# A change to a kernel

A Trainium2 kernel in Tile. Each change is traced through the code before it is run; then its result is given, and at the end why.

## The inputs

From the reference program:

~~~python
D_MODEL = 1024
BATCH = 1
SEQ = 256
DEPTH = 2
GRID_W = 64
CTX_LEN = 256
N_EVEN = (DEPTH + 1) // 2
N_ODD = DEPTH // 2
EPS = 1e-6
ROPE_BASE = 10000.0
CHUNK = 128
Q_BLOCK = 128
RET_HEADS = 8
RET_DK = 64
RET_DV = 64
RET_WIDTH = RET_HEADS * RET_DV
SSD_HEADS = 8
SSD_HEADDIM = 64
SSD_INNER = SSD_HEADS * SSD_HEADDIM
SSD_GROUPS = 2
SSD_STATE = 128
SSD_CONV = 5
CONV_CH = SSD_INNER + 2 * SSD_GROUPS * SSD_STATE
IN0_SPLITS = [RET_WIDTH, 2 * RET_WIDTH, 3 * RET_WIDTH, 4 * RET_WIDTH, 4 * RET_WIDTH + SSD_INNER, 4 * RET_WIDTH + SSD_INNER + CONV_CH]
IN0_WIDTH = 4 * RET_WIDTH + SSD_INNER + CONV_CH + 2 * SSD_HEADS
MIX0_WIDTH = RET_WIDTH + SSD_INNER
MLA_HEADS = 16
QK_NOPE = 64
QK_ROPE = 32
V_HEAD = 64
KV_RANK = 256
Q_RANK = 768
IN1_WIDTH = Q_RANK + KV_RANK + QK_ROPE
MLA_WIDTH = MLA_HEADS * V_HEAD
_FF_CEIL = -(-8 * D_MODEL // 3)
D_FF = -(-_FF_CEIL // 256) * 256
kernel_name = 'hybrid_retention_ssd_mla_prefix_dit'
~~~

The reference program's inputs, by name, type and shape:

~~~text
x: float32 [1, 256, 1024]
c: float32 [1, 1024]
ctx: float32 [1, 256, 1024]
c_ctx: float32 [1024]
w_ada: float32 [2, 1024, 6144]
b_ada: float32 [2, 6144]
w_ffn_gate: float32 [2, 1024, 2816]
w_ffn_up: float32 [2, 1024, 2816]
w_ffn_down: float32 [2, 2816, 1024]
ret_ssd_w_in: float32 [1, 1024, 3600]
ssd_conv_w: float32 [1, 5, 1024]
ssd_conv_b: float32 [1, 1024]
ssd_dt_bias: float32 [1, 2, 8]
ssd_a_log: float32 [1, 2, 8]
ssd_d: float32 [1, 8]
ssd_norm_w: float32 [1, 512]
ret_decay_logit: float32 [1, 2, 8]
ret_gn_w: float32 [1, 512]
ret_ssd_w_out: float32 [1, 1024, 1024]
mla_w_in: float32 [1, 1024, 1056]
mla_q_norm_w: float32 [1, 768]
mla_w_uq: float32 [1, 768, 1536]
mla_kv_norm_w: float32 [1, 256]
mla_w_ukv: float32 [1, 256, 2048]
mla_w_out: float32 [1, 1024, 1024]
final_norm_w: float32 [1024]
~~~

## The kernel

This version passes the check below. Parts that the changes do not touch are left out, as marked.

~~~python
from contextlib import ExitStack
from collections import deque
import numpy as np
import concourse.bass as bass
import concourse.tile as tile
from concourse import mybir
from concourse._compat import with_exitstack
F32 = mybir.dt.float32
F32R = mybir.dt.float32r
I32 = mybir.dt.int32
AF = mybir.ActivationFunctionType
ALU = mybir.AluOpType
AX = mybir.AxisListType
PSUM = bass.MemoryType.PSUM
EPS = 1e-6
NHEAP = 75
LA = 4
LD = 2
PVD = 2
F1 = 3
FA, RK = (1, 3, 5, 7), 3
ADA, ADB, FB = (2,), (2,), (1, 3, 4, 5, 7)
NGP = 5
F2 = 4
MS = {mybir.EngineType.PE}
NRAW = 4
CTX = (0, 256)
LAT = (256, 512)
PC, PBA, PCW, PCB, PGN, PSN, PD, PDT, PAL, PDL, PQN, PKN, PFN = 0, 16, 112, 152, 160, 164, 168, 172, 188, 204, 220, 226, 228
PID, PS2, PS8 = 236, 364, 366
NPRM = 374
CPM, CPR, CEB, CLO = 0, 128, 256, 258
NCST = 386
MAGIC = 0x5F3759DF
class Feed:
    def __init__(self, nc, rawp, tile):
        self.nc, self.rawp, self.tile = nc, rawp, tile
        self.loads, self.units = [], []
        self.raw, self.parts = {}, {}
        self.nl = self.ns = self.nu = 0
        self.last = {}
    def add(self, ap, parts):
        li, c = len(self.loads), 0
        self.loads.append((ap, sum(parts)))
        for n in parts:
            self.last[li] = len(self.units)
            self.units.append((li, c, n))
            c += n
    def load_to(self, li):
        while self.nl <= min(li, len(self.loads) - 1):
            ap, n = self.loads[self.nl]
            t = self.rawp.tile([128, 2112], F32, tag="raw", name="raw")
            self.nc.sync.dma_start(out=t[:, 0:n], in_=ap)
            self.raw[self.nl] = t
            self.nl += 1
    def split_to(self, u, eng=None):
        while self.ns <= min(u, len(self.units) - 1):
            li, c0, n = self.units[self.ns]
            self.load_to(li + LD - 1)
            src = self.raw[li][:, c0:c0 + n]
            hi, lo = self.tile("wh", F32R), self.tile("wl", F32R)
            self.nc.scalar.copy(hi[:, 0:n], src)
            (eng or self.nc.vector).tensor_tensor(lo[:, 0:n], src, hi[:, 0:n].bitcast(F32), op=ALU.subtract)
            self.parts[self.ns] = (hi, lo)
            if self.last[li] == self.ns:
                del self.raw[li]
                self.load_to(li + LD)
            self.ns += 1
    def get(self, la):
        u = self.nu
        self.nu += 1
        self.split_to(u + la)
        return self.parts.pop(u)
@with_exitstack
def hybrid_kernel(ctx, tc, xin, prm_in, cst_in, ph_in, wad0, wadr, wad, wv, win0, win, wo0, wgu, wdn, wi1, wukv, wuq, wo1, out, dbg=None):
    nc = tc.nc
    PE, DVE, ACT, POOL = nc.tensor, nc.vector, nc.scalar, nc.gpsimd
    dbg = dbg or {}
    CSE, GSE, MSE, AFE = DVE, DVE, POOL, DVE
    cpool = ctx.enter_context(tc.tile_pool(name="cpool", bufs=1))
    small = ctx.enter_context(tc.tile_pool(name="small", bufs=24))
    rawp = ctx.enter_context(tc.tile_pool(name="rawp", bufs=NRAW))
    heap = ctx.enter_context(tc.tile_pool(name="heap", bufs=NHEAP))
    dram = ctx.enter_context(tc.tile_pool(name="dram", bufs=1, space=bass.MemoryType.DRAM))
    psp = ctx.enter_context(tc.tile_pool(name="psp", bufs=8, space=PSUM))
    def T(nm, dt=F32):
        return heap.tile([128, 528], dt, tag="t", name=nm)[:, 0:512]
    def B(nm):
        return psp.tile([128, 512], F32, tag="b", name=nm)
    def S(nm, n=96, dt=F32):
        return small.tile([128, 96], dt, tag="s", name=nm)[:, 0:n]
    def dump(name, src, rows=128):
        if name in dbg:
            nc.sync.dma_start(out=dbg[name], in_=src)
    prm = cpool.tile([128, NPRM], F32, tag="prm", name="prm")
    cst = cpool.tile([128, NCST], F32, tag="cst", name="cst")
    ones = cpool.tile([128, 128], F32, tag="ones", name="ones")
    ident = prm[:, PID:PID + 128]
    feed = Feed(nc, rawp, lambda nm, dt: heap.tile([128, 528], dt, tag="t", name=nm))
    K8 = [512, 512]
# ... lines 101 to 108 left out
    def add_ffn(i):
        for half in range(2):
            for m in range(11):
                feed.add(wgu[i, half * 11 + m], K8 * 2)
            for m in range(8):
                feed.add(wdn[i, half * 8 + m], [512, 512, 384])
# ... lines 115 to 124 left out
    add_ffn(1)
    def split(x, nm, cols=(0, 512)):
        c0, c1 = cols
        hi, lo = T(nm + "h", F32R), T(nm + "l", F32R)
        ACT.copy(hi[:, c0:c1], x[:, c0:c1])
        DVE.tensor_tensor(lo[:, c0:c1], x[:, c0:c1], hi[:, c0:c1].bitcast(F32), op=ALU.subtract)
        return hi, lo
    def mm3(ps, wh, wl, xh, xl, first, last):
        PE.matmul(ps, wh, xh, start=first, stop=False)
        PE.matmul(ps, wh, xl, start=False, stop=False)
        PE.matmul(ps, wl, xh, start=False, stop=last)
    def gemm(x, nk, cols=(0, 512), mid=None):
        c0, c1 = cols
        ps = B("g")
        for k in range(nk):
            if k % 4 == 0:
                wh, wl = feed.get(LA)
            xh, xl = x[k]
            w = slice((k % 4) * 128, (k % 4 + 1) * 128)
            mm3(ps[:, c0:c1], wh[:, w], wl[:, w], xh[:, c0:c1], xl[:, c0:c1], k == 0, k == nk - 1)
            if mid:
                mid(k)
        return ps
    def gemm_group(x, nk, n_t, cols=(0, 512), on_k=None):
        cols = cols if isinstance(cols, list) else [cols] * n_t
        w = [[feed.get(0) for _ in range((nk + 3) // 4)] for _ in range(n_t)]
        pss = [B("g") for _ in range(n_t)]
        for k in range(nk):
# ... lines 153 to 158 left out
            for n, ps in enumerate(pss):
                c0, c1 = cols[n]
                wh, wl = w[n][k // 4]
                mm3(ps[:, c0:c1], wh[:, s], wl[:, s], xh[:, c0:c1], xl[:, c0:c1], k == 0, k == nk - 1)
        return pss
    def rsqrt(x, n):
        i = S("ri", n, I32)
        DVE.tensor_scalar(out=i, in0=x.bitcast(I32), scalar1=1, scalar2=None, op0=ALU.logical_shift_right)
        r = S("rj", n, I32)
        DVE.tensor_scalar(out=r, in0=i, scalar1=-1, scalar2=MAGIC, op0=ALU.mult, op1=ALU.add)
        r = r.bitcast(F32)
        for a, b, c in ((0.5, None, -1.5), (0.375 ** 0.5, -1.25 / 0.375 ** 0.5, 1.875)):
            t, r2 = S("rt", n), S("rr", n)
            DVE.scalar_tensor_tensor(out=t, in0=r, scalar=a if b else -a, in1=r, op0=ALU.mult, op1=ALU.mult)
            DVE.tensor_tensor(t, t, x, op=ALU.mult)
            if b:
                DVE.scalar_tensor_tensor(out=t, in0=t, scalar=b, in1=t, op0=ALU.add, op1=ALU.mult)
            DVE.scalar_tensor_tensor(out=r2, in0=t, scalar=abs(c), in1=r, op0=ALU.add, op1=ALU.mult)
            r = r2
        return r
    def softplus(x, n):
        na, e, d, s, z, t, m = (S("sp%d" % i, n) for i in range(7))
        DVE.scalar_tensor_tensor(out=na, in0=x, scalar=-1.0, in1=x, op0=ALU.mult, op1=ALU.min)
        ACT.activation(e, na, AF.Exp)
        DVE.tensor_scalar(out=d, in0=e, scalar1=2.0, scalar2=None, op0=ALU.add)
        DVE.reciprocal(d, d)
        DVE.tensor_tensor(s, e, d, op=ALU.mult)
        DVE.tensor_tensor(z, s, s, op=ALU.mult)
        DVE.tensor_scalar(out=t, in0=z, scalar1=1.0 / 15, scalar2=None, op0=ALU.mult)
        for c in (13, 11, 9, 7, 5, 3):
            DVE.scalar_tensor_tensor(out=t, in0=t, scalar=1.0 / c, in1=z, op0=ALU.add, op1=ALU.mult)
        DVE.scalar_tensor_tensor(out=t, in0=t, scalar=1.0, in1=s, op0=ALU.add, op1=ALU.mult)
        DVE.tensor_scalar(out=m, in0=x, scalar1=0.0, scalar2=None, op0=ALU.max)
        r = S("spr", n)
        DVE.scalar_tensor_tensor(out=r, in0=t, scalar=2.0, in1=m, op0=ALU.mult, op1=ALU.add)
        return r
    def bcast_rows(r, nch):
        ps = B("rb")
        for c in range(nch):
            PE.matmul(ps[:, c * 128:(c + 1) * 128], r[:, c:c + 1].to_broadcast([128, 128]), ident, start=True, stop=True)
        return ps
    def rstd(sumsqs, chunks, n):
        ps = B("st")
        nch = len(chunks)
        ms = None
        for i, q in enumerate(sumsqs):
            o = i * nch
            for j, c in enumerate(chunks):
                PE.matmul(ps[:, o + j:o + j + 1], q[:, c * 128:(c + 1) * 128], ones[:, 0:1], start=True, stop=True)
            m = S("ms", nch)
            if ms is None:
                DVE.tensor_scalar(out=m, in0=ps[:, o:o + nch], scalar1=1.0 / n, scalar2=EPS, op0=ALU.mult, op1=ALU.add)
            else:
                DVE.scalar_tensor_tensor(out=m, in0=ps[:, o:o + nch], scalar=1.0 / n, in1=ms, op0=ALU.mult, op1=ALU.add)
            ms = m
        return bcast_rows(rsqrt(ms, nch), nch)
    class SumSq:
        def __init__(self, cols):
            self.cols, self.acc = cols, []
        def add(self, x, last=False):
            c0, c1 = self.cols
            q = T("sq")
            ACT.activation(q[:, c0:c1], x[:, c0:c1], AF.Square)
            if last or not self.acc:
                self.acc.append(q)
            else:
                POOL.tensor_tensor(self.acc[0][:, c0:c1], self.acc[0][:, c0:c1], q[:, c0:c1], op=ALU.add)
    mod = [cpool.tile([128, 48, 2], F32, tag="mod%d" % l, name="mod%d" % l) for l in range(2)]
    badj = cpool.tile([128, 2, 48], F32, tag="badj", name="badj")
    csil = cpool.tile([128, 8, 32], F32, tag="csil", name="csil")
    piece_in, piece_ps = {}, {}
    def piece_load(k):
        piece_in[k] = [T("pc") for _ in range(4)]
        for g in range(4):
            nc.sync.dma_start(out=piece_in[k][g], in_=wad0[k, g])
    def piece_mm(k):
        t = piece_in.pop(k)
        ps = piece_ps[k] = B("ad")
        for i in range(2):
            for g in range(4):
                PE.matmul(ps[32 * g:32 * g + 32, 0:256], csil[:, 2 * g + i, :], t[g][:, i * 256:i * 256 + 256], start=(i == 0), stop=(i == 1), tile_position=(0, 32 * g))
    def piece_sel(k):
        ev = T("adev")
        ACT.copy(ev[:, 0:256], piece_ps.pop(k)[:, 0:256])
        p2 = B("ad2")
        for b in range(2):
            PE.matmul(p2[:, 2 * b:2 * b + 2], ev[:, b * 128:(b + 1) * 128], prm[:, PS2:PS2 + 2], start=True, stop=True)
        m = mod[0][:, 0:16, :].rearrange("p (s k) r -> p s k r", s=2)[:, :, k, :]
        bb = badj[:, 0, 0:16].rearrange("p (s k) -> p s k", s=2)[:, :, k:k + 1]
        DVE.tensor_tensor(m, p2[:, 0:4].rearrange("p (s r) -> p s r", s=2), bb.to_broadcast([128, 2, 2]), op=ALU.add)
    ada_src = [(0, 1), (0, 2), (1, 0), (1, 1), (1, 2)]
    ada_raw = deque()
    ada_next = [0]
    def ada_load(n=1):
        for _ in range(n):
            i = ada_next[0]
            if i >= 40:
                return
            if i < 16 or i >= 32:
                r = rawp.tile([128, 2112], F32, tag="raw", name="ar")
                nc.sync.dma_start(out=r[:, 0:2048], in_=wadr[i // 8 % 4 if i < 32 else 2, i % 8])
                t = [r[:, g * 512:(g + 1) * 512] for g in range(4)]
            else:
                t = [T("ar") for _ in range(4)]
                for g in range(4):
                    nc.sync.dma_start(out=t[g], in_=wad[i // 8 - 2, i % 8, g])
            ada_raw.append(t)
            ada_next[0] += 1
    def ada_gen(i, ahead=1):
        l, s = ada_src[i]
        ps = B("ad")
        for kt in range(8):
            if not ada_raw:
                ada_load()
            t = ada_raw.popleft()
            for g in range(4):
                PE.matmul(ps[32 * g:32 * g + 32, :], csil[:, kt, :], t[g], start=(kt == 0), stop=(kt == 7), tile_position=(0, 32 * g))
            if ahead and (ada_next[0] < 16 or ada_next[0] >= 32):
                ada_load()
            if kt < 7:
                yield
        ev = T("adev")
        ACT.copy(ev, ps)
        yield
        p2 = B("ad2")
        for b in range(4):
            PE.matmul(p2[:, 8 * b:8 * b + 8], ev[:, b * 128:(b + 1) * 128], prm[:, PS8:PS8 + 8], start=True, stop=True)
        o = s * 16
        DVE.tensor_tensor(
            mod[l][:, o:o + 16, :].rearrange("p (g b) r -> p b g r", g=4),
            p2[:, 0:32].rearrange("p (b g r) -> p b g r", b=4, g=4),
            badj[:, l, o:o + 16].rearrange("p (g b) -> p b g", g=4).unsqueeze(3).to_broadcast([128, 4, 4, 2]), op=ALU.add)
        yield
    ada_done = [0]
    def ada_all():
        for i in range(5):
            yield from ada_gen(i)
            ada_done[0] = i + 1
    ada_it = ada_all()
    def ada_step(n=1):
        for _ in range(n):
            next(ada_it, None)
    def ada_until(i):
        while ada_done[0] < i:
            if next(ada_it, "end") == "end":
                break
    def modulate(h, rb, l, shift, scale, parts, x):
        c0, c1 = parts[0][0], parts[-1][1]
        def on_k(k):
            u, a, hi, lo = T("nu"), T("na"), T("xh", F32R), T("xl", F32R)
            DVE.tensor_tensor(u[:, c0:c1], h[k][:, c0:c1], rb[:, 0:c1 - c0], op=ALU.mult)
            for p, q, r in parts:
                sc, sh = mod[l][:, scale * 8 + k, r:r + 1], mod[l][:, shift * 8 + k, r:r + 1]
                ACT.activation(hi[:, p:q], u[:, p:q], AF.Identity, bias=sh, scale=sc)
                DVE.tensor_scalar(out=a[:, p:q], in0=u[:, p:q], scalar1=sc, scalar2=sh, op0=ALU.mult, op1=ALU.add)
            DVE.tensor_tensor(lo[:, c0:c1], a[:, c0:c1], hi[:, c0:c1].bitcast(F32), op=ALU.subtract)
            x.append((hi, lo))
        return on_k
    BOTH = [(0, 256, 1), (256, 512, 0)]
    LATP = [(256, 512, 0)]
    nc.sync.dma_start(out=prm, in_=prm_in)
    h = []
    for k in range(8):
        t = T("h")
        nc.sync.dma_start(out=t, in_=xin[k])
        h.append(t)
    piece_load(0)
    feed.load_to(0)
    piece_load(1)
    DVE.memset(ones, 1.0)
    DVE.memset(csil, 0.0)
    cc = prm[:, PC:PC + 16]
    th = S("th", 16)
    ACT.activation(th, cc, AF.Tanh, scale=0.5)
    DVE.tensor_scalar(out=th, in0=th, scalar1=0.5, scalar2=0.5, op0=ALU.mult, op1=ALU.add)
    DVE.tensor_tensor(csil[:, :, 0:2], th.rearrange("p (k r) -> p k r", r=2), cc.rearrange("p (k r) -> p k r", r=2), op=ALU.mult)
    DVE.tensor_copy(badj, prm[:, PBA:PBA + 96].rearrange("p (l c) -> p l c", l=2))
    for o in (8, 32):
        DVE.tensor_scalar(out=badj[:, :, o:o + 8], in0=badj[:, :, o:o + 8], scalar1=1.0, scalar2=None, op0=ALU.add)
    with tc.manual_schedule(engines=MS):
        sps = [B("st") for _ in range(4)]
        acc = [None, None]
        NS = 2
        for k in range(8):
# ... lines 343 to 348 left out
            if k >= NS:
                if acc[e] is None:
                    acc[e] = q
                else:
                    (POOL, DVE)[e].tensor_tensor(acc[e], acc[e], q, op=ALU.add)
            if k < NS or k >= 6:
                q = q if k < NS else acc[e]
                for c in range(4):
                    PE.matmul(sps[c][:, 0:1], q[:, c * 128:(c + 1) * 128], ones[:, 0:1], start=(k == 0), stop=(k == 7))
        ms = S("ms", 4)
        for c in range(4):
            DVE.tensor_scalar(out=ms[:, c:c + 1], in0=sps[c][:, 0:1], scalar1=1.0 / 1024, scalar2=EPS, op0=ALU.mult, op1=ALU.add)
        sps = q = acc = None
        piece_mm(0)
        r = rsqrt(ms, 4)
        feed.split_to(1, POOL)
        rb = bcast_rows(r, 4)
        piece_sel(0)
        rs = T("rs")
        ACT.copy(rs, rb)
        DVE.tensor_tensor(h[0], h[0], rb, op=ALU.mult)
        rb = None
        for k in range(1, 8):
            POOL.tensor_tensor(h[k], h[k], rs, op=ALU.mult)
    x0 = []
    def on_k(k):
        a, hi, lo = T("na"), T("xh", F32R), T("xl", F32R)
        for p, q, r in BOTH:
            sc, sh = mod[0][:, 8 + k, r:r + 1], mod[0][:, k, r:r + 1]
            ACT.activation(hi[:, p:q], h[k][:, p:q], AF.Identity, bias=sh, scale=sc)
            DVE.tensor_scalar(out=a[:, p:q], in0=h[k][:, p:q], scalar1=sc, scalar2=sh, op0=ALU.mult, op1=ALU.add)
        DVE.tensor_tensor(lo, a, hi.bitcast(F32), op=ALU.subtract)
        x0.append((hi, lo))
    gps = [B("g") for _ in range(6)]
    def group_mm(k):
        xh, xl = x0[k]
        w = [feed.get(2) for _ in range(2)]
        for n, ps in enumerate(gps):
            wh, wl = w[n // 3]
            sl = slice((n % 3) * 128, (n % 3 + 1) * 128)
            mm3(ps, wh[:, sl], wl[:, sl], xh, xl, k == 0, k == 7)
# ... lines 390 to 408 left out
    for n in range(6):
        t = T("xr")
        ACT.copy(t, gps[n])
        xr.append(t)
    gps = None
    la_r = cpool.tile([128, 16], F32, tag="lar", name="la_r")
    nd = S("nd", 16)
    DVE.tensor_scalar(out=nd, in0=prm[:, PDL:PDL + 16], scalar1=-1.0, scalar2=None, op0=ALU.mult)
    spd = softplus(nd, 16)
    DVE.tensor_scalar(out=la_r, in0=spd, scalar1=-1.0, scalar2=None, op0=ALU.mult)
    na = cpool.tile([128, 16], F32, tag="na", name="na")
    ACT.activation(na, prm[:, PAL:PAL + 16], AF.Exp)
    DVE.tensor_scalar(out=na, in0=na, scalar1=-1.0, scalar2=None, op0=ALU.mult)
    def silu(u, eng):
        t = T("th")
        ACT.activation(t, u, AF.Tanh)
        if eng is DVE:
            DVE.scalar_tensor_tensor(out=u, in0=t, scalar=1.0, in1=u, op0=ALU.add, op1=ALU.mult)
        else:
            ACT.activation(t, t, AF.Copy, bias=1.0)
            eng.tensor_tensor(u, u, t, op=ALU.mult)
    chalf = cpool.tile([128, 48], F32, tag="chalf", name="chalf")
    DVE.tensor_scalar(out=chalf, in0=prm[:, PCW:PCW + 48], scalar1=0.5, scalar2=None, op0=ALU.mult)
    def conv(m, src, eng=None):
        eng = eng or DVE
        acc = T("cv")
        w = lambda d: chalf[:, 5 * m + d:5 * m + d + 1]
        ACT.activation(acc, src, AF.Identity, bias=chalf[:, 40 + m:41 + m], scale=w(2))
        a3 = acc.rearrange("p (s t) -> p s t", s=2)
        p3 = src.rearrange("p (s t) -> p s t", s=2)
        for d in (0, 1, 3, 4):
            o = d - 2
            lo, hi = max(0, -o), 256 - max(0, o)
            eng.scalar_tensor_tensor(out=a3[:, :, lo:hi], in0=p3[:, :, lo + o:hi + o], scalar=w(d), in1=a3[:, :, lo:hi], op0=ALU.mult, op1=ALU.add)
        return acc
    vc = [T("vc") for _ in range(4)]
    dtr = S("dtr", 64).rearrange("p (c n) -> p c n", c=4)
    wvp = [feed.get(0) for _ in range(8)]
    xbc = []
    for c in range(4):
        vps = [B("v") for _ in range(2)]
# ... lines 450 to 458 left out
        if c == 3:
            feed.split_to(feed.nu - 1 + LA)
        xbc.append(conv(c, xr[c]))
        for hf in range(2):
            ps = vps[hf]
# ... lines 464 to 467 left out
            DVE.tensor_tensor(vc[c][:, hf * 256:(hf + 1) * 256].rearrange("p (n d) -> p n d", n=4), v3,
                              sm.unsqueeze(2).to_broadcast([128, 4, 64]), op=ALU.add)
            DVE.tensor_tensor(dtr[:, c, hf * 8:hf * 8 + 8], ps[:, 256:264], prm[:, PDT + hf * 8:PDT + hf * 8 + 8], op=ALU.add)
    wvp = vps = ps = None
    for c in range(4):
        dump("vc%d" % c, vc[c])
    dump("x0h", x0[0][0].bitcast(F32))
    tri = T("tri")
    nc.sync.dma_start(out=tri, in_=ph_in[0])
    spt = softplus(dtr.rearrange("p c n -> p (c n)"), 64)
    dt = cpool.tile([128, 4, 16], F32, tag="dt", name="dt")
    DVE.tensor_copy(dt, spt.rearrange("p (c n) -> p c n", c=4))
    la = cpool.tile([128, 4, 16], F32, tag="la", name="la")
    DVE.tensor_tensor(la, dt, na.unsqueeze(1).to_broadcast([128, 4, 16]), op=ALU.mult)
    ddt = cpool.tile([128, 4, 8], F32, tag="ddt", name="ddt")
    DVE.tensor_tensor(ddt, dt[:, :, 0:8], dt[:, :, 8:16], op=ALU.subtract)
    cum = cpool.tile([128, 4, 16], F32, tag="cum", name="cum")
    tot = cpool.tile([128, 4, 16], F32, tag="tot", name="tot")
    wj = cpool.tile([128, 4, 16], F32, tag="wj", name="wj")
    etot = cpool.tile([128, 4, 16], F32, tag="etot", name="etot")
    cumd = dram.tile([24, 512], F32, tag="cumd", name="cumd")
    wfar = cpool.tile([128, 16], F32, tag="wfar", name="wfar")
    def ssd_decays():
# ... lines 491 to 501 left out
        for d in range(2):
            DVE.tensor_copy(cum[:, :, 8 * d:8 * d + 8], p[:, 64 * d:64 * d + 64].rearrange("p (c n) -> p c n", c=4)[:, :, 8 * d:8 * d + 8])
            ACT.copy(cumr[32 * d:32 * d + 8, :], pr[32 * d:32 * d + 8, :])
            nc.sync.dma_start(out=cumd[8 * d:8 * d + 8, :], in_=cumr[32 * d:32 * d + 8, :])
        cx = T("cx")
        ACT.copy(cx[0:8, 0:128], cumr[0:8, 256:384])
        DVE.tensor_scalar(out=cx[0:8, 128:256], in0=cumr[0:8, 384:512], scalar1=cumr[0:8, 383:384], scalar2=None, op0=ALU.add)
        DVE.tensor_scalar(out=cx[32:40, 256:384], in0=cumr[32:40, 256:384], scalar1=cumr[32:40, 384:385], scalar2=None, op0=ALU.add)
        ACT.copy(cx[32:40, 384:512], cumr[32:40, 384:512])
        nc.sync.dma_start(out=cumd[16:24, 0:256], in_=cx[0:8, 0:256])
        nc.sync.dma_start(out=cumd[16:24, 256:512], in_=cx[32:40, 256:512])
        DVE.tensor_copy(tot, p[:, 128:192].rearrange("p (c n) -> p c n", c=4))
        DVE.tensor_tensor(wj, tot, cum, op=ALU.subtract)
        ACT.activation(wj, wj, AF.Exp)
        DVE.tensor_tensor(wj, wj, dt, op=ALU.mult)
# ... lines 517 to 521 left out
    for m in range(4, 8):
        if m < 6:
            xbc.append(conv(m, xr[m]))
        else:
            ps = gemm(x0, 8)
            xr = None
            xbc.append(conv(m, ps))
            ada_step()
    ssd_decays()
    tri = ps = None
    for m in (4, 6, 5, 7, 0, 1, 2, 3):
        silu(xbc[m], CSE)
    for m in range(8):
        dump("xbc%d" % m, xbc[m])
    dump("dt", dt.rearrange("p c n -> p (c n)"))
    dump("cum", cum.rearrange("p c n -> p (c n)"))
    xst = []
    def xs_transpose():
        for c in range(4):
            ps = B("tp")
            for m in range(4):
                PE.transpose(ps[:, m * 128:(m + 1) * 128], xbc[m][:, c * 128:(c + 1) * 128], ident)
            t = T("xst")
            ACT.copy(t, ps)
            xst.append(t)
            yield
    yssd = []
    xm = [None] * 8
    zg, yret = {}, {}
    ysp = [None]
    def ssd_scores(g):
        bm, cm = xbc[4 + g], xbc[6 + g]
        res = []
        for parts in (((0, 0, 512),), ((1, 0, 512),), ((2, 256, 512), (3, 256, 512))):
            ps = B("sc")
            o = 0
            for j, i0, i1 in parts:
                PE.matmul(ps[:, o:o + i1 - i0], bm[:, j * 128:(j + 1) * 128], cm[:, i0:i1], start=True, stop=True)
                o += i1 - i0
            t = T("sc")
            ACT.copy(t, ps)
            res.append(t)
        xbc[4 + g] = xbc[6 + g] = None
        return res
    bcs = {}
    def bc_load(hd):
        for d in range(3):
            bcs[hd, d] = T("bc")
            nc.sync.dma_start(out=bcs[hd, d], in_=cumd[8 * d + hd:8 * d + hd + 1, :].to_broadcast([128, 512]))
    def ssd_mask(hd, sc):
        if hd < 7:
            bc_load(hd + 1)
        u = [bcs.pop((hd, d)) for d in range(3)]
        M, sel = T("M"), T("sel")
        v4 = lambda t: t.rearrange("p (c i) -> p c i", c=4)
        v22 = lambda t: t.rearrange("p (a b i) -> p a b i", a=2, b=2)
        POOL.tensor_tensor(v4(M), v4(u[0]), cum[:, :, hd:hd + 1].to_broadcast([128, 4, 128]), op=ALU.subtract)
        for c in range(4):
            cc = slice(c * 128, (c + 1) * 128)
            DVE.scalar_tensor_tensor(out=M[:, cc], in0=u[1][:, cc], scalar=cum[:, c, 8 + hd:9 + hd], in1=M[:, cc], op0=ALU.subtract, op1=ALU.min)
            ACT.activation(sel[:, cc], cst[:, CLO:CLO + 128], AF.Identity, bias=dt[:, c, 8 + hd:9 + hd], scale=ddt[:, c, hd:hd + 1])
        ACT.activation(M, M, AF.Exp)
        MSE.tensor_tensor(M, M, sel, op=ALU.mult)
        two = sel
        ACT.activation(u[2], u[2], AF.Exp)
        ACT.activation(v22(u[0])[:, :, 1, :], v22(u[0])[:, :, 1, :], AF.Exp)
        ACT.activation(v22(u[1])[:, :, 0, :], v22(u[1])[:, :, 0, :], AF.Exp)
        far = ((wfar[:, hd:hd + 1], wj[:, 0, 8 + hd:9 + hd]), (wj[:, 1, hd:hd + 1], wfar[:, 8 + hd:9 + hd]))
        blk = lambda t, c: t[:, c * 128:(c + 1) * 128]
        a0 = T("a0")
        w = lambda d, j: wj[:, j, 8 * d + hd:8 * d + hd + 1]
        DVE.tensor_tensor(blk(a0, 0), blk(sc[0], 0), blk(M, 0), op=ALU.mult)
        DVE.tensor_tensor(blk(M, 1), blk(sc[1], 1), blk(M, 1), op=ALU.mult)
        m2 = M.rearrange("p (c i) -> p c i", c=4)[:, 2:4]
        DVE.tensor_tensor(m2, sc[2].rearrange("p (c i) -> p c i", c=4)[:, 0:4:3], m2, op=ALU.mult)
        DVE.scalar_tensor_tensor(out=blk(a0, 1), in0=blk(sc[0], 1), scalar=w(0, 0), in1=blk(u[0], 1), op0=ALU.mult, op1=ALU.mult)
        DVE.scalar_tensor_tensor(out=blk(u[1], 0), in0=blk(sc[1], 0), scalar=w(1, 1), in1=blk(u[1], 0), op0=ALU.mult, op1=ALU.mult)
        DVE.scalar_tensor_tensor(out=blk(u[0], 3), in0=blk(sc[2], 1), scalar=w(0, 2), in1=blk(u[0], 3), op0=ALU.mult, op1=ALU.mult)
        DVE.scalar_tensor_tensor(out=blk(u[1], 2), in0=blk(sc[2], 2), scalar=w(1, 3), in1=blk(u[1], 2), op0=ALU.mult, op1=ALU.mult)
        for j in range(2):
            tw = two[:, 256 * j:256 * j + 256]
            ACT.activation(tw, u[2][:, 0:256], AF.Copy, scale=far[j][0])
            DVE.scalar_tensor_tensor(out=tw, in0=u[2][:, 256:512], scalar=far[j][1], in1=tw, op0=ALU.mult, op1=ALU.add)
            AFE.tensor_tensor(tw if j else a0[:, 256:512], sc[j][:, 256:512], tw, op=ALU.mult)
        return ((0, 0, a0), (1, 128, blk(M, 1)), (1, 0, blk(u[1], 0)), (1, 256, two[:, 256:512]),
                (2, 256, blk(M, 2)), (2, 384, blk(u[0], 3)), (3, 384, blk(M, 3)), (3, 256, blk(u[1], 2)))
    def pv(ps, hds, v, a):
        for q in range(8):
            for n, hd in enumerate(hds):
                j, i0, m = a[n][q]
                PE.matmul(ps[64 * n:64 * n + 64, i0:i0 + m.shape[1]], v[j][:, hd * 64:hd * 64 + 64], m,
                          start=(q == 0), stop=(q == 7), tile_position=(0, 64 * n))
    def ssd_gen():
        bc_load(0)
        sc = ssd_scores(0)
        yield
        yield from xs_transpose()
        a = {}
        def heads(p):
            ps = B("ys")
            pv(ps, (2 * p, 2 * p + 1), xst, (a.pop(2 * p), a.pop(2 * p + 1)))
            y = xbc[p]
            DVE.scalar_tensor_tensor(out=y, in0=xbc[p], scalar=prm[:, PD + p:PD + p + 1], in1=ps, op0=ALU.mult, op1=ALU.add)
            yssd.append(y)
        for hd in range(8):
            if hd == 4:
                sc = ssd_scores(1)
            a[hd] = ssd_mask(hd, sc)
            yield
            if hd % 2 == PVD % 2 and hd >= PVD:
                heads(len(yssd))
                yield
        for p in range(len(yssd), 4):
            heads(p)
            yield
        xst.clear()
    raw = {}
    def rope(ps, scale):
        t = T("qk")
        ACT.activation(t, ps, AF.Copy, scale=scale)
        return t
    def rope2(t):
        tl = t[:, 256:512]
        ps = B("pm")
        PE.matmul(ps[:, 0:256], cst[:, CPR:CPR + 128], tl, start=True, stop=True)
        r = T("rt")
        DVE.tensor_tensor(r[:, 0:256], ps[:, 0:256], rop[:, 256:512], op=ALU.mult)
        POOL.tensor_tensor(tl, tl, rop[:, 0:256], op=ALU.mult)
        DVE.tensor_tensor(tl, tl, r[:, 0:256], op=ALU.add)
    H2 = (slice(0, 64), slice(64, 128))
    def lay(p):
        t = raw.pop(("k", p))
        ks = [T("ks", F32R) for _ in range(2)]
        for n in range(2):
            a, b = H2[n], H2[1 - n]
            ACT.copy(ks[n][a, :], t[a, :])
            DVE.tensor_tensor(ks[n][b, :], t[a, :], ks[n][a, :].bitcast(F32), op=ALU.subtract)
        t = raw.pop(("q", p))
        qd = [T("qd", F32R) for _ in range(2)]
        ql = T("ql", F32R)
        for n in range(2):
            a, b = H2[n], H2[1 - n]
            ACT.copy(qd[n][a, :], t[a, :])
            ACT.copy(qd[n][b, :], t[a, :])
            DVE.tensor_tensor(ql[a, :], t[a, :], qd[n][a, :].bitcast(F32), op=ALU.subtract)
        return ks, qd, ql
    def ret_masks(hd):
        f, b = T("mf"), T("mb")
        ACT.activation(f, efc, AF.Exp, scale=la_r[:, hd:hd + 1])
        ACT.activation(b, ebc, AF.Exp, scale=la_r[:, 8 + hd:9 + hd])
        POOL.affine_select(out=f[:, 0:128], in_=f[:, 0:128], compare_op=ALU.is_ge, fill=0.0, base=0, pattern=[[1, 128]], channel_multiplier=-1)
        POOL.affine_select(out=b[:, 128:256], in_=b[:, 128:256], compare_op=ALU.is_gt, fill=0.0, base=0, pattern=[[-1, 128]], channel_multiplier=1)
        f2 = f.rearrange("p (a b i) -> p a b i", a=2, b=2)
        b2 = b.rearrange("p (a b i) -> p a b i", a=2, b=2)
        POOL.tensor_tensor(f2[:, :, 0, :], f2[:, :, 0, :], b2[:, :, 1, :], op=ALU.add)
        POOL.tensor_tensor(f[:, 384:512], f[:, 384:512], b[:, 0:128], op=ALU.add)
        POOL.tensor_tensor(b[:, 256:384], b[:, 256:384], f[:, 128:256], op=ALU.add)
        POOL.tensor_copy(b2[:, :, 1, :], f2[:, :, 0, :])
        return f, b
    def ret_gen():
        for p in range(4):
            mk = [ret_masks(2 * p), ret_masks(2 * p + 1)]
            yield
            ks, qd, ql = lay(p)
            yield
            yps = B("yr")
            def scores(j):
                i0 = 0 if j < 2 else 256
                w = 512 - i0
                am = []
                for n in range(2):
                    ps = B("rs")
                    s = slice(j * 128, (j + 1) * 128)
                    PE.matmul(ps[:, 0:w], ks[n][:, s], qd[n][:, i0:512], start=True, stop=False)
                    PE.matmul(ps[:, 0:w], ks[n][H2[n], s], ql[H2[n], i0:512], start=False, stop=True)
                    f, b = mk[n]
                    a = T("ra")
                    DVE.tensor_tensor(a[:, 0:w], ps[:, 0:w], (f, b, f, b)[j][:, 0:w], op=ALU.mult)
                    am.append(a)
                return am
            am = scores(0)
            for j in range(4):
                i0 = 0 if j < 2 else 256
                w = 512 - i0
                nx = scores(j + 1) if j < 3 else None
                for n in range(2):
                    hd = 2 * p + n
                    PE.matmul(yps[H2[n], i0:512], vc[j][:, hd * 64:hd * 64 + 64], am[n][:, 0:w], start=(j == 0), stop=(j == 3), tile_position=(0, 64 * n))
                am = nx
                yield
            y, q = T("yr"), T("yq")
            ACT.copy(y, yps)
            ACT.activation(q, yps, AF.Square)
            ks = qd = ql = mk = yps = am = nx = f = b = None
            yield
            ps = B("gn")
            for c in range(4):
                PE.matmul(ps[:, 2 * c:2 * c + 2], q[:, c * 128:(c + 1) * 128], cst[:, CEB:CEB + 2], start=True, stop=True)
            ms = S("ms", 8)
            DVE.tensor_scalar(out=ms, in0=ps[:, 0:8], scalar1=1.0 / 64, scalar2=EPS, op0=ALU.mult, op1=ALU.add)
            r = rsqrt(ms, 8)
            re = T("re")
            DVE.tensor_copy(re.rearrange("p (n d) -> p n d", n=8), r.unsqueeze(2).to_broadcast([128, 8, 64]))
            q = ps = None
            yield
            rb = B("rb")
            for c in range(4):
                PE.matmul(rb[:, c * 128:(c + 1) * 128], re[:, c * 128:(c + 1) * 128], ident, start=True, stop=True)
            DVE.scalar_tensor_tensor(out=y, in0=y, scalar=prm[:, PGN + p:PGN + p + 1], in1=rb, op0=ALU.mult, op1=ALU.mult)
            yret[p] = y
            y = re = rb = None
            yield
    side = deque([ssd_gen(), ret_gen()])
    def fill(n, left=0):
        while n > 0 and len(side) > left:
            try:
                next(side[0])
                n -= 1
            except StopIteration:
                side.popleft()
    todo = []
    def roped():
        key, p, t = todo.pop()
        rope2(t)
        raw[key, p] = t
    def midA(k):
        if k in FA:
            fill(1, 1)
        if k == RK and todo:
            roped()
        if k in ADA:
            ada_step()
    def midB(k):
        if k in FB:
            fill(1)
        if k in ADB:
            ada_step()
    def gate():
        ps = gemm(x0, 8, mid=midB)
        t = T("zg")
        ACT.activation(t, ps, AF.Copy, scale=0.5)
        silu(t, GSE)
        return t
    rop = T("rop")
    nc.sync.dma_start(out=rop, in_=ph_in[1])
    for p in range(4):
        for key, scale in (("q", 1.0), ("k", 0.125)):
            t = rope(gemm(x0, 8, mid=midA), scale)
            todo.append((key, p, t))
    fill(1000, 1)
    efc, ebc = T("ef"), T("eb")
    nc.sync.dma_start(out=efc, in_=ph_in[2])
    nc.sync.dma_start(out=ebc, in_=ph_in[3])
    def gated():
        for p in list(zg):
            if p in yret:
                y = yret.pop(p)
                DVE.tensor_tensor(y, y, zg.pop(p), op=ALU.mult)
                xm[4 + p] = split(y, "m")
    roped()
    rop = None
    sss = SumSq((0, 512))
    for m in range(8):
        t = gate()
        if m < 4:
            DVE.tensor_tensor(yssd[m], yssd[m], t, op=ALU.mult)
            sss.add(yssd[m], last=(m == 3))
        else:
            zg[m - 4] = t
        if m == 4:
            rs = rstd(sss.acc, [0, 1, 2, 3], 512)
            for p in range(4):
                DVE.scalar_tensor_tensor(out=yssd[p], in0=yssd[p], scalar=prm[:, PSN + p:PSN + p + 1], in1=rs, op0=ALU.mult, op1=ALU.mult)
                xm[p] = split(yssd[p], "m")
                yssd[p] = xbc[p] = None
            rs = sss = None
        t = None
        gated()
    x0 = t = None
    h = []
    for k in range(8):
        t = T("h")
        nc.sync.dma_start(out=t, in_=xin[k])
        h.append(t)
    t = None
    def residual(k, ps, l, gate, parts):
        for a, b, r in parts:
            DVE.scalar_tensor_tensor(out=h[k][:, a:b], in0=ps[:, a:b], scalar=mod[l][:, gate * 8 + k, r:r + 1], in1=h[k][:, a:b], op0=ALU.mult, op1=ALU.add)
    def project(x, l, gate, parts, tick=lambda: None, NG=4, on_k=None):
        cols = (parts[0][0], parts[-1][1])
        ss = SumSq(cols)
        k = 0
        pss = gemm_group(x, 8, NG, cols, on_k=on_k)
        for k in range(8):
            ps = pss[k] if k < NG else gemm(x, 8, cols)
            residual(k, ps, l, gate, parts)
            ss.add(h[k], last=(k == 7))
            tick()
        return ss
    def ffn(l, ss, parts, started=lambda: None, tick=lambda: None):
        cols = (parts[0][0], parts[-1][1])
        c0, c1 = cols
        chunks = list(range(c0 // 128, c1 // 128))
        rb = rstd(ss.acc, chunks, 1024)
        x = []
        on_k = modulate(h, rb, l, 3, 4, parts, x)
        so = SumSq(cols)
        for half in range(2):
            hid = []
            pre = None
            for m in range(11):
                if half == 0 and m < 2:
                    if m == 0:
                        pre = gemm_group(x, 8, 4, cols, on_k=on_k)
# ... lines 836 to 842 left out
                DVE.tensor_tensor(sg[:, c0:c1], sg[:, c0:c1], pu[:, c0:c1], op=ALU.mult)
                hid.append(split(sg, "hd", cols))
                if half == 0 and m == 1:
                    started()
            if half == 1:
                x = None
            for k in range(8):
                ps = gemm(hid, 11, cols)
                residual(k, ps, l, 5, parts)
                if half == 1:
                    so.add(h[k], last=(k == 7))
                if half == 1:
                    tick()
            hid = None
        return so
    def tail(k):
        if k == 3:
            fill(1000)
            gated()
            ada_until(1)
    ss = project(xm, 0, 2, BOTH, tick=ada_load, NG=NGP, on_k=tail)
    xm = vc = xst = xbc = zg = yssd = None
    efc = ebc = rop = None
    dump("h1", h[1])
    ada_until(2)
    ss = ffn(0, ss, BOTH, started=lambda: ada_until(3), tick=ada_load)
    dump("h2", h[1])
    rb = rstd(ss.acc, [0, 1, 2, 3], 1024)
    x1 = []
    on_k = modulate(h, rb, 1, 0, 1, BOTH, x1)
    mla = T("mla")
    nc.sync.dma_start(out=mla, in_=ph_in[4])
    mC, mS = mla[:, 0:256], mla[:, 256:512]
    pss = gemm_group(x1, 8, 7, cols=[(0, 512)] * 3 + [LAT] * 4, on_k=on_k)
    ada_until(4)
    ckv = []
    for m in range(2):
# ... lines 880 to 882 left out
        ACT.activation(q, pss[m], AF.Square)
        ckv.append((t, q))
    kpe = T("kpe")
    ACT.copy(kpe, pss[2])
    def rope_mla(t, o):
        ps = B("pm")
        tl = t[:, o:o + 256]
        PE.matmul(ps[:, 0:256], cst[:, CPM:CPM + 128], tl, start=True, stop=True)
        r = T("rr")
        DVE.tensor_tensor(r[:, 0:256], ps[:, 0:256], mS, op=ALU.mult)
        DVE.tensor_tensor(tl, tl, mC, op=ALU.mult)
        DVE.tensor_tensor(tl, tl, r[:, 0:256], op=ALU.add)
    rope_mla(kpe, 256)
    cq = []
    ssq = SumSq(LAT)
    xkv = []
    for m in range(6):
        ps = pss[3 + m] if m < 4 else gemm(x1, 8, LAT)
        t = T("cq")
        ACT.copy(t[:, 256:512], ps[:, 256:512])
        ssq.add(ps, last=(m == 5))
        cq.append(t)
        if m == 3:
            pss = None
            rb = rstd([q for _, q in ckv], [0, 1, 2, 3], 256)
            for n, (t, _) in enumerate(ckv):
                DVE.scalar_tensor_tensor(out=t, in0=t, scalar=prm[:, PKN + n:PKN + n + 1], in1=rb, op0=ALU.mult, op1=ALU.mult)
                xkv.append(split(t, "kv"))
            rb = ckv = None
    x1 = None
    SC = float(96.0 ** -0.5)
    R96 = slice(0, 96)
    xq, xo = [], []
    kH, kL, qH, qL, va = {}, {}, {}, {}, {}
    kpeh, kpel = split(kpe, "kpe")
    def dmar(o, i):
        nc.sync.dma_start(out=o.bitcast(F32), in_=i.bitcast(F32))
    def place_k(p, ps):
        for n in range(2):
            kH[2 * p + n], kL[2 * p + n] = T("kH", F32R), T("kL", F32R)
            hi, lo, s = kH[2 * p + n], kL[2 * p + n], ps[H2[n], :]
            ACT.copy(hi[0:64, :], s)
            DVE.tensor_tensor(lo[0:64, :], s, hi[0:64, :].bitcast(F32), op=ALU.subtract)
            dmar(hi[64:96, :], kpeh[0:32, :])
            dmar(lo[64:96, :], kpel[0:32, :])
    def place_v(c, u, ps):
        v = T("va")
        ACT.copy(v, ps)
        va[c, u] = v
    def place_q(p, ps):
        qH[p], qL[p] = T("qH", F32R), T("qL", F32R)
        for n in range(2):
            o = slice(256 * n, 256 * n + 256)
            s = ps[H2[n], 256:512]
            ACT.copy(qH[p][0:64, o], s)
            DVE.tensor_tensor(qL[p][0:64, o], s, qH[p][0:64, o].bitcast(F32), op=ALU.subtract)
            g = (2 * p + n) % 4
            dmar(qH[p][64:96, o], qpe[p // 2][0][32 * g:32 * g + 32, 0:256])
            dmar(qL[p][64:96, o], qpe[p // 2][1][32 * g:32 * g + 32, 0:256])
    qpe = {}
    def half_steps(u):
        w = [feed.get(0) for _ in range(4)]
        for m in range(4):
# ... lines 946 to 951 left out
            if m % 2:
                yield
        for c in range(4):
            ps = B("va")
# ... lines 956 to 978 left out
    def scores(hd):
        p, o = hd // 2, (hd % 2) * 256
        P = []
# ... lines 982 to 994 left out
    def turn(P, pt):
        for qt in range(2):
            ps = B("tp")
            for c in range(4):
                PE.transpose(ps[:, c * 128:(c + 1) * 128], P[qt][:, c * 128:(c + 1) * 128], ident)
            o = pt.rearrange("p (c q) -> p c q", c=4)[:, :, qt * 128:(qt + 1) * 128]
            (ACT.copy if qt == 0 else DVE.tensor_copy)(o, ps.rearrange("p (c q) -> p c q", c=4))
    def attend(p, pt):
        ps = B("ya")
        for c in range(4):
            for n in range(2):
                hd = 2 * p + n
                PE.matmul(ps[H2[n], 0:256], va[c, hd // 8][:, (hd % 8) * 64:(hd % 8) * 64 + 64], pt[:, n * 1024 + c * 256:n * 1024 + c * 256 + 256],
                          start=(c == 0), stop=(c == 3), tile_position=(0, 64 * n))
        hi, lo = T("oh", F32R), T("ol", F32R)
        ACT.copy(hi[:, 256:512], ps[:, 0:256])
        DVE.tensor_tensor(lo[:, 256:512], ps[:, 0:256], hi[:, 256:512].bitcast(F32), op=ALU.subtract)
        xo.append((hi, lo))
    def attention():
        Ps, pts = {}, {}
        for hd in range(18):
# ... lines 1016 to 1022 left out
            if hd >= 2:
                p = (hd - 2) // 2
                if hd % 2 == 0:
                    pts[p] = rawp.tile([128, 2112], F32, tag="raw", name="pt")
# ... lines 1027 to 1056 left out
        DVE.scalar_tensor_tensor(out=o[:, 0:256], in0=h[k][:, 256:512], scalar=prm[:, PFN + k:PFN + k + 1], in1=rb[:, 0:256], op0=ALU.mult, op1=ALU.mult)
        (nc.sync if k % 2 == 0 else nc.scalar).dma_start(out=out[k], in_=o[:, 0:256])
def _consts():
# ... lines 1060 to 1083 left out
    def tables(rot):
        t = np.arange(256)
        row, col = (t // 64).astype(f), (t % 64).astype(f)
        n = rot // 4
        inv = np.power(f(10000.0), -np.arange(n, dtype=f) / f(n)).astype(f)
        ang = np.concatenate([row[:, None] * inv, col[:, None] * inv], -1).astype(f)
        return np.cos(ang).T, np.sin(ang).T
    c, s = tables(64)
    ph[1, :, 0:256] = np.tile(c, (4, 1))
    ph[1, :, 256:512] = np.tile(np.concatenate([-s, s]), (2, 1))
    c, s = tables(32)
    ph[4, :, 0:256] = np.tile(np.concatenate([c, c]), (4, 1))
    ph[4, :, 256:512] = np.tile(np.concatenate([-s, s]), (4, 1))
    return pc, cst, ph
def _layout(inp):
# ... lines 1099 to 1117 left out
    def tiles(w, nk, n_per):
        m = w.shape[1] // 128
        t = w.reshape(nk, 128, m, 128).transpose(2, 1, 0, 3).reshape(m, 128, nk * 128)
        return t.reshape(m // n_per, n_per, 128, nk * 128).transpose(0, 2, 1, 3).reshape(m // n_per, 128, n_per * nk * 128)
# ... lines 1122 to 1138 left out
    t = tiles(np.concatenate([w[:, 768:1024], np.tile(w[:, 1024:1056], (1, 4)), w[:, 0:768], w[:, 0:128]], 1), 8, 2)
# ... lines 1140 to 1148 left out
_ORDER = ["xin", "prm", "cst", "ph", "wad0", "wadr", "wad", "wv", "win0", "win", "wo0", "wgu", "wdn", "wi1", "wukv", "wuq", "wo1"]
def kernel(**inputs):
# ... lines 1151 to 1155 left out
    for name in _ORDER:
        a = np.ascontiguousarray(laid[name])
        arrays[f"in_{name}_dram"] = a
        args.append(nc.dram_tensor(f"in_{name}_dram", a.shape, mybir.dt.from_np(a.dtype), kind="ExternalInput").ap())
    out = nc.dram_tensor("out_0_dram", (8, 128, 256), F32, kind="ExternalOutput").ap()
# ... lines 1161 to 1166 left out
~~~

## The check

Each version is built for the chip and then run in the instruction-level simulator with its race detector on. The run must end, and the outputs must be finite and agree with the reference within bounds. A version can fail by a data race, a semaphore race, a deadlock, NaN or inf, wrong values, a read of memory that it has not written, or a refusal by the build. The simulator fills memory that was never written with NaN and refuses most reads of bytes that still belong to an earlier tile. Tile gives a tile its slot at its first write; tiles of one tag take their slots in the order in which the code first writes them, while other ready work may be reordered; a deadlock over slots is found when the kernel is built.

## Change 1, to the kernel above

~~~diff
--- before.py
+++ after.py
@@ -19,6 +19,7 @@
 PVD = 2
 F1 = 3
 FA, RK = (1, 3, 5, 7), 3
+RS = 2
 ADA, ADB, FB = (2,), (2,), (1, 3, 4, 5, 7)
 NGP = 5
 F2 = 4
@@ -197,7 +198,7 @@
         for c in range(nch):
             PE.matmul(ps[:, c * 128:(c + 1) * 128], r[:, c:c + 1].to_broadcast([128, 128]), ident, start=True, stop=True)
         return ps
-    def rstd(sumsqs, chunks, n):
+    def rstd_r(sumsqs, chunks, n):
         ps = B("st")
         nch = len(chunks)
         ms = None
@@ -211,7 +212,9 @@
             else:
                 DVE.scalar_tensor_tensor(out=m, in0=ps[:, o:o + nch], scalar=1.0 / n, in1=ms, op0=ALU.mult, op1=ALU.add)
             ms = m
-        return bcast_rows(rsqrt(ms, nch), nch)
+        return rsqrt(ms, nch)
+    def rstd(sumsqs, chunks, n):
+        return bcast_rows(rstd_r(sumsqs, chunks, n), len(chunks))
     class SumSq:
         def __init__(self, cols):
             self.cols, self.acc = cols, []
@@ -568,7 +571,7 @@
         for d in range(3):
             bcs[hd, d] = T("bc")
             nc.sync.dma_start(out=bcs[hd, d], in_=cumd[8 * d + hd:8 * d + hd + 1, :].to_broadcast([128, 512]))
-    def ssd_mask(hd, sc):
+    def ssd_exps(hd):
         if hd < 7:
             bc_load(hd + 1)
         u = [bcs.pop((hd, d)) for d in range(3)]
@@ -581,11 +584,13 @@
             DVE.scalar_tensor_tensor(out=M[:, cc], in0=u[1][:, cc], scalar=cum[:, c, 8 + hd:9 + hd], in1=M[:, cc], op0=ALU.subtract, op1=ALU.min)
             ACT.activation(sel[:, cc], cst[:, CLO:CLO + 128], AF.Identity, bias=dt[:, c, 8 + hd:9 + hd], scale=ddt[:, c, hd:hd + 1])
         ACT.activation(M, M, AF.Exp)
-        MSE.tensor_tensor(M, M, sel, op=ALU.mult)
-        two = sel
         ACT.activation(u[2], u[2], AF.Exp)
         ACT.activation(v22(u[0])[:, :, 1, :], v22(u[0])[:, :, 1, :], AF.Exp)
         ACT.activation(v22(u[1])[:, :, 0, :], v22(u[1])[:, :, 0, :], AF.Exp)
+        return u, M, sel
+    def ssd_mask(hd, sc, u, M, sel):
+        MSE.tensor_tensor(M, M, sel, op=ALU.mult)
+        two = sel
         far = ((wfar[:, hd:hd + 1], wj[:, 0, 8 + hd:9 + hd]), (wj[:, 1, hd:hd + 1], wfar[:, 8 + hd:9 + hd]))
         blk = lambda t, c: t[:, c * 128:(c + 1) * 128]
         a0 = T("a0")
@@ -623,10 +628,16 @@
             y = xbc[p]
             DVE.scalar_tensor_tensor(out=y, in0=xbc[p], scalar=prm[:, PD + p:PD + p + 1], in1=ps, op0=ALU.mult, op1=ALU.add)
             yssd.append(y)
+        nx = ssd_exps(0)
+        yield
         for hd in range(8):
             if hd == 4:
                 sc = ssd_scores(1)
-            a[hd] = ssd_mask(hd, sc)
+            ex = nx
+            if hd < 7:
+                nx = ssd_exps(hd + 1)
+                yield
+            a[hd] = ssd_mask(hd, sc, *ex)
             yield
             if hd % 2 == PVD % 2 and hd >= PVD:
                 heads(len(yssd))
@@ -678,10 +689,12 @@
         POOL.tensor_tensor(b[:, 256:384], b[:, 256:384], f[:, 128:256], op=ALU.add)
         POOL.tensor_copy(b2[:, :, 1, :], f2[:, :, 0, :])
         return f, b
-    def ret_gen():
-        for p in range(4):
+    def ret_gen(p0, p1):
+        for p in range(p0, p1):
             mk = [ret_masks(2 * p), ret_masks(2 * p + 1)]
             yield
+            while ("k", p) not in raw:
+                yield
             ks, qd, ql = lay(p)
             yield
             yps = B("yr")
@@ -731,22 +744,21 @@
             yret[p] = y
             y = re = rb = None
             yield
-    side = deque([ssd_gen(), ret_gen()])
-    def fill(n, left=0):
-        while n > 0 and len(side) > left:
+    def fill(n):
+        while n > 0 and side:
             try:
                 next(side[0])
                 n -= 1
             except StopIteration:
                 side.popleft()
-    todo = []
+    todo, zs = [], []
     def roped():
         key, p, t = todo.pop()
         rope2(t)
         raw[key, p] = t
     def midA(k):
         if k in FA:
-            fill(1, 1)
+            fill(1)
         if k == RK and todo:
             roped()
         if k in ADA:
@@ -754,22 +766,39 @@
     def midB(k):
         if k in FB:
             fill(1)
+        if k == RK and todo:
+            roped()
         if k in ADB:
             ada_step()
+    sss = SumSq((0, 512))
+    def ssd_fin():
+        while len(zs) < 4:
+            yield
+        for m in range(4):
+            DVE.tensor_tensor(yssd[m], yssd[m], zs[m], op=ALU.mult)
+            sss.add(yssd[m], last=(m == 3))
+            if m % 2:
+                yield
+        r = rstd_r(sss.acc, [0, 1, 2, 3], 512)
+        yield
+        rs = bcast_rows(r, 4)
+        for p in range(4):
+            DVE.scalar_tensor_tensor(out=yssd[p], in0=yssd[p], scalar=prm[:, PSN + p:PSN + p + 1], in1=rs, op0=ALU.mult, op1=ALU.mult)
+            xm[p] = split(yssd[p], "m")
+        yield
     def gate():
         ps = gemm(x0, 8, mid=midB)
         t = T("zg")
         ACT.activation(t, ps, AF.Copy, scale=0.5)
         silu(t, GSE)
         return t
-    rop = T("rop")
+    side = deque([ssd_gen(), ret_gen(0, RS), ssd_fin(), ret_gen(RS, 4)])
+    rop, efc, ebc = T("rop"), T("ef"), T("eb")
     nc.sync.dma_start(out=rop, in_=ph_in[1])
     for p in range(4):
         for key, scale in (("q", 1.0), ("k", 0.125)):
             t = rope(gemm(x0, 8, mid=midA), scale)
             todo.append((key, p, t))
-    fill(1000, 1)
-    efc, ebc = T("ef"), T("eb")
     nc.sync.dma_start(out=efc, in_=ph_in[2])
     nc.sync.dma_start(out=ebc, in_=ph_in[3])
     def gated():
@@ -778,24 +807,12 @@
                 y = yret.pop(p)
                 DVE.tensor_tensor(y, y, zg.pop(p), op=ALU.mult)
                 xm[4 + p] = split(y, "m")
-    roped()
-    rop = None
-    sss = SumSq((0, 512))
     for m in range(8):
         t = gate()
         if m < 4:
-            DVE.tensor_tensor(yssd[m], yssd[m], t, op=ALU.mult)
-            sss.add(yssd[m], last=(m == 3))
+            zs.append(t)
         else:
             zg[m - 4] = t
-        if m == 4:
-            rs = rstd(sss.acc, [0, 1, 2, 3], 512)
-            for p in range(4):
-                DVE.scalar_tensor_tensor(out=yssd[p], in0=yssd[p], scalar=prm[:, PSN + p:PSN + p + 1], in1=rs, op0=ALU.mult, op1=ALU.mult)
-                xm[p] = split(yssd[p], "m")
-                yssd[p] = xbc[p] = None
-            rs = sss = None
-        t = None
         gated()
     x0 = t = None
     h = []
~~~

### Trace

1. The diff, in order.
- `RS = 2` adds a constant.
- `rstd` is split into `rstd_r` and `bcast_rows`, with the same PSUM tag "b" tiles and the same small tiles.
- `ssd_mask` is split into `ssd_exps` (loads of bc tiles, M, sel, exponentials) and a remainder taking `u, M, sel`.
- `ssd_gen` runs `ssd_exps(hd + 1)` one head ahead, with new yields.
- `ret_gen` gets a range `p0, p1` and a wait loop on `raw`.
- `fill` loses `left`; `midA` calls `fill(1)`; `midB` may call `roped()`.
- `sss` moves up; `ssd_fin` is new, with list `zs`.
- `side` becomes four generators; the tiles `efc, ebc` are named before the q/k loop; `fill(1000, 1)` is gone.
- The z loop stores gates in `zs`, and the `m == 4` block, `roped()` and `rop = None` go.

2. `rstd_r`: its last line is `return rsqrt(ms, nch)`, and `rstd` passes `len(chunks)` to `bcast_rows`. The old `nch` was the same number, so callers in `ffn` get the same operations.

3. `ssd_exps` and `ssd_mask`: is the changed order of the M product harmful? `MSE.tensor_tensor(M, M, sel, ...)` now follows the exponentials of `u`, which touch neither M nor sel. `two = sel` is overwritten only after that product in the same function. The operands are all SBUF for POOL, which the Trainium skill bars from PSUM, and the passing code has the same multiply on POOL, so the engine choice is legal.

4. Lookahead keys. `bc_load(0)` runs at the start of `ssd_gen`. `ssd_exps(0)` loads head 1 and pops head 0; `ssd_exps(1)` loads 2 and pops 1; `ssd_exps(7)` loads nothing and pops 7. At `hd == 7`, `ex = nx` holds the result of `ssd_exps(7)`. Every pop has its key. At `hd == 4`, `sc` is replaced before `ssd_mask(4, ...)`, and `ssd_exps` does not use `sc`, so the right scores meet each head.

5. Heap slots, as a check for a build deadlock. The worst place looks like `ssd_mask(2)`. Live there: x0 16, vc 4, xbc 8, xst 4, two q/k tiles, rop 1, feed pairs 5 × 2 = 10 (`LA = 4`), scores 3, a[0] and a[1] with 5 tiles each, head 2 with u, M, sel and a0 (6), the lookahead 5 and bc tiles 3. The sum is 16+4+8+4+2+1+10+3+10+6+5+3 = 72 against `NHEAP = 75`. At `ssd_mask(4)` xbc is down to 4 and q/k tiles are up to 4, giving 70. A transient `rt` or `adev` fits. The count shows no certain exhaustion.

6. How many steps does `ssd_gen` now hold? One after `ssd_scores(0)`, four in `xs_transpose`, one after `ssd_exps(0)`. Heads 0 to 6 give two each, 14; head 7 gives one. `heads` yields after hd 2, 4 and 6 (three), and the final loop, with `len(yssd)` equal to 3, gives one. The total is 1+4+1+14+1+3+1 = 25.

7. How many fills does the q/k loop make? `gemm(x0, 8, mid=midA)` calls `mid(k)` for k = 0..7, and `FA = (1, 3, 5, 7)` gives four fills. With four p and two keys there are 8 gemms, so 32 fills. In the passing code `fill(1, 1)` stopped once only `ret_gen` was left; now `while n > 0 and side` has no such floor.

8. By hand: fills 1 to 4 fall in gemm 0 (q, p=0): the scores and three transposes. Fill 12 is gemm 2 at k=7: `ssd_mask(2)`. Fills 21 to 24 fall in gemm 5 and fill 25 in gemm 6 (q, p=3) at k=1, which emits `heads(3)` and its yield. At k=3, fill 26 calls `next(side[0])`, meets `StopIteration`, pops the generator, keeps `n == 1` and goes round again: `side[0]` is now `ret_gen(0, RS)`.

9. What does its first step read? `mk = [ret_masks(0), ret_masks(1)]` issues `ACT.activation(f, efc, AF.Exp, scale=...)` and `ACT.activation(b, ebc, AF.Exp, scale=...)`. Who wrote `efc` by then? The new line `rop, efc, ebc = T("rop"), T("ef"), T("eb")` only names the tiles; the line under it loads `rop` alone. The writes are `nc.sync.dma_start(out=efc, in_=ph_in[2])` and `nc.sync.dma_start(out=ebc, in_=ph_in[3])`, which still stand after the `for p in range(4)` loop, hence after fill 32.

10. Could dependency tracking hold the activation until that DMA? Dependencies follow the order in which the code issues instructions. The DMA comes later, so at most it is ordered after the read. At the read `efc` has had no first write and so has no slot of its own. No earlier line writes under that name. The masks for heads 0 and 1 at fill 26, and for heads 2 and 3 if pair 0 ended within the loop, rest on unwritten bytes. Fills 26 to 32 are seven steps, so at least p = 0 is hit on every schedule.

11. Remaining places. `lay(0)` needs `raw["k", 0]`, which the k=3 call of `roped()` has set long before; the new `while ("k", p) not in raw` covers pair 3, whose last tile is roped in `midB` at the first gate. `fill` runs before `roped` inside one `midA`, which is harmless with that wait. `ssd_fin` waits for `len(zs) < 4` and yields, so it cannot spin within one `fill(1)`; `fill(1000)` in `tail` comes after all gates, when `zs` holds four. `gemm_group`, where `tail` is called, is partly left out.

12. Ranking. The read of `efc` and `ebc` before their loads is fixed by counts of 25 steps against 32 fills, independent of engine timing. The heap total, with a few slots of margin, is only a possible concern, and a refusal by the builder over the slotless tile would be the same defect caught sooner. The forecast is a failure by a read of memory never written.

Verdict before the run: it reads memory that it has not written, or goes out of bounds (chance of passing: 3 in 100).

### Result

The version read memory that it had not written, or went out of bounds.

~~~text
RuntimeError: Attempt to read data for sbuf tensor ef_1232 (id: 246) accessed memory that's potentially conflicting with
  - xst_1299 (line 88, id: 260)
~~~

## Trying a fix

Steps 9 and 10 found this fault. The message's reader is `ef_1232`, the tile that `ret_masks` reads as `efc`; 246 is its id. The other line names `xst_1299`, id 260, from line 88. A repair must write `efc` and `ebc` before the masks; loads at the head of `ret_gen` do so without adding two tiles to step 5's peak.

~~~diff
--- before.py
+++ after.py
@@ -691,4 +691,7 @@
         return f, b
     def ret_gen(p0, p1):
+        if p0 == 0:
+            nc.sync.dma_start(out=efc, in_=ph_in[2])
+            nc.sync.dma_start(out=ebc, in_=ph_in[3])
         for p in range(p0, p1):
             mk = [ret_masks(2 * p), ret_masks(2 * p + 1)]
@@ -800,6 +803,4 @@
             t = rope(gemm(x0, 8, mid=midA), scale)
             todo.append((key, p, t))
-    nc.sync.dma_start(out=efc, in_=ph_in[2])
-    nc.sync.dma_start(out=ebc, in_=ph_in[3])
     def gated():
         for p in list(zg):
~~~

`ret_gen(0, RS)` now issues both loads in the same step as its first masks, so every read follows a write, and `ret_gen(RS, 4)` reuses the tiles. By then `ssd_gen` has ended, so step 5's 72 tiles do not grow. The main risk is a heap deadlock: the two tables now take their slots earlier, and `zs` and the overlapped generators hold more tiles in the gate loop, where a rough count stays below `NHEAP = 75`. Left-out lines keep some doubt. Chance of passing: 83 in 100.

The patched version passed the check.

The run confirms that the two loads in `ret_gen` supply the missing writes and that the heap suffices; the patched version was not run on a chip. The patch cures the fault and keeps the lookahead and the interleaving. The loads are issued in the same fill as the first masks. "step 5's 72 tiles" is false: at `ssd_mask(2)` six `xbc` tiles remain, which makes 70.

## Why change 1 failed

The deciding rule is the one stated with the check: a tile gets its slot at its first write, and naming it is no write. Before change 1, `fill(1000, 1)` and the argument `left` held `ret_gen` back until both tables had been loaded, ahead of the gates. A chip would be harmed: by the code's own order, the masks would be built from whatever those bytes held (not run).

The trace in hindsight. The forecast was right. Steps 6 to 10 decided it. One number is false: step 5 has "xbc 8" at `ssd_mask(2)`, but `ssd_scores(0)` has already run `xbc[4 + g] = xbc[6 + g] = None`, so 6 remain and the sum is 70, not 72; its 70 at `ssd_mask(4)` recounts correctly. Step 10 left open whether pair 0 ends within the loop; it does not, since a pair takes nine steps and seven fills remain. The patched version, with the same lookahead, settles the slot doubt.

To carry over. When generator steps are pulled earlier by a changed fill loop, count the steps against the fills, and check that every table the next generator reads is loaded in program order before its first read of it, be it earlier or at the head of the same step, not merely named.
